# A change to a kernel

A Trainium2 kernel in raw Bass. Each change is traced through the code before it is run; then its result is given, and at the end why.

## The inputs

From the reference program:

~~~python
D_MODEL = 1024
BATCH = 1
SEQ = 512
DEPTH = 1
HEAD_DIM = 64
MIX_WIDTH = D_MODEL
RWKV_WIDTH = MIX_WIDTH // 2
FOX_WIDTH = MIX_WIDTH - RWKV_WIDTH
RWKV_HEADS = RWKV_WIDTH // HEAD_DIM
FOX_HEADS = FOX_WIDTH // HEAD_DIM
DECAY_LORA = 64
AAA_LORA = 64
GATE_LORA = 128
RWKV_IN = 3 * RWKV_WIDTH + DECAY_LORA + AAA_LORA + GATE_LORA
FOX_IN = 3 * FOX_WIDTH + FOX_HEADS
IN_WIDTH = RWKV_IN + FOX_IN
RWKV_SPLITS = [RWKV_WIDTH, 2 * RWKV_WIDTH, 3 * RWKV_WIDTH,
               3 * RWKV_WIDTH + DECAY_LORA, 3 * RWKV_WIDTH + DECAY_LORA + AAA_LORA]
FOX_SPLITS = [FOX_WIDTH, 2 * FOX_WIDTH, 3 * FOX_WIDTH]
Q_BLOCK = 128
N_EXPERTS = 32
TOP_K = 4
D_FF = D_MODEL
MOE_BLOCK = 128
SWIGLU_ALPHA = 1.702
SWIGLU_LIMIT = 7.0
RMS_EPS = 1e-5
RWKV_GN_EPS = 64e-5
kernel_name = "hymba_rwkv7_fox_moe_layer"
_drawn_inputs = setup_inputs
def setup_inputs(seed: int = 0) -> dict:
    key = jax.random.key(seed)
    ks = jax.random.split(key, 25)
    L = DEPTH
    f32 = jnp.float32
    def nrm(k, shape, scale):
        return scale * jax.random.normal(k, shape, f32)
    return {
        "x": jax.random.normal(ks[0], (BATCH, SEQ, D_MODEL), f32),
        "attn_norm_g": 1.0 + nrm(ks[1], (L, D_MODEL), 0.02),
        "w_in": nrm(ks[2], (L, D_MODEL, IN_WIDTH), D_MODEL ** -0.5),
        "rwkv_mu": jax.random.uniform(ks[3], (L, RWKV_IN), f32),
        "rwkv_w0": jax.random.uniform(ks[4], (L, RWKV_WIDTH), f32, -6.0, -0.5),
        "rwkv_w_up": nrm(ks[5], (L, DECAY_LORA, RWKV_WIDTH), 0.5 * DECAY_LORA ** -0.5),
        "rwkv_a0": nrm(ks[6], (L, RWKV_WIDTH), 0.5),
        "rwkv_a_up": nrm(ks[7], (L, AAA_LORA, RWKV_WIDTH), AAA_LORA ** -0.5),
        "rwkv_g_up": nrm(ks[8], (L, GATE_LORA, RWKV_WIDTH), GATE_LORA ** -0.5),
        "rwkv_k_k": 0.85 + nrm(ks[9], (L, RWKV_WIDTH), 0.02),
        "rwkv_k_a": 1.0 + nrm(ks[10], (L, RWKV_WIDTH), 0.02),
        "rwkv_r_k": nrm(ks[11], (L, RWKV_HEADS, HEAD_DIM), 0.1),
        "rwkv_ln_w": 1.0 + nrm(ks[12], (L, RWKV_WIDTH), 0.02),
        "rwkv_ln_b": nrm(ks[13], (L, RWKV_WIDTH), 0.01),
        "fox_f_bias": jax.random.uniform(ks[14], (L, FOX_HEADS), f32, 1.0, 4.0),
        "fox_out_g": 1.0 + nrm(ks[15], (L, FOX_WIDTH), 0.02),
        "w_out": nrm(ks[16], (L, MIX_WIDTH, D_MODEL), MIX_WIDTH ** -0.5),
        "ffn_norm_g": 1.0 + nrm(ks[17], (L, D_MODEL), 0.02),
        "router_w": nrm(ks[18], (L, D_MODEL, N_EXPERTS), D_MODEL ** -0.5),
        "router_b": nrm(ks[19], (L, N_EXPERTS), 0.01),
        "expert_w1": nrm(ks[20], (L, N_EXPERTS, D_MODEL, 2 * D_FF), D_MODEL ** -0.5),
        "expert_b1": nrm(ks[21], (L, N_EXPERTS, 2 * D_FF), 0.01),
        "expert_w2": nrm(ks[22], (L, N_EXPERTS, D_FF, D_MODEL), D_FF ** -0.5),
        "expert_b2": nrm(ks[23], (L, N_EXPERTS, D_MODEL), 0.01),
        "final_norm_g": 1.0 + nrm(ks[24], (D_MODEL,), 0.02),
    }
def setup_inputs(seed=0):
    import zlib
    import numpy as np
    out = dict(_drawn_inputs(seed))
    spreads = {}
    factors = {'rwkv_w_up': 2.772,
     'rwkv_k_k': 3.683,
     'rwkv_ln_w': 3.328,
     'rwkv_ln_b': 6.506,
     'expert_b1': 8.0,
     'expert_b2': 8.0,
     'final_norm_g': 2.852}
    for name, (base, spread) in spreads.items():
        noise = np.random.default_rng([zlib.crc32(name.encode()), seed]).standard_normal(out[name].shape)
        drawn = base * np.exp(spread * noise) if base else spread * noise
        out[name] = __import__('jax').numpy.asarray(drawn.astype(out[name].dtype))
    for name, factor in factors.items():
        out[name] = (out[name] * factor).astype(out[name].dtype)
    return out
~~~

## The kernel

This version passes the check below. Parts that the changes do not touch are left out, as marked.

~~~python
import concourse.bass as bass
from concourse import mybir
from contextlib import ExitStack
# ... lines 4 to 9 stand in the diff
    ALU = mybir.AluOpType
    ACT = mybir.ActivationFunctionType
    AX = mybir.AxisListType.X
    P = 128
    T, D = x.shape[1], x.shape[2]
    TT, KT = T // P, D // P
    H, N = r_k.shape[1], r_k.shape[2]
    HW = H * N
    JT = HW // P
    LORA = w_up.shape[1]
    C = P
    NC = T // C
    MID = C // 2
    FOX0 = 3 * HW + 2 * LORA + g_up.shape[1]
    E, F2 = router_w.shape[2], w1.shape[3]
    FT = F2 // 2 // P
    TOPK = 4
    NS = 96
    EXTRA = -(-T // NS) - 1
    NOVF = 22
    assert NOVF >= T * TOPK // NS and NOVF % 2 == 0
    NB = E + NOVF
# ... lines 32 to 47 stand in the diff
        xs = sb("xs", [P, TT, D])
        hT = sb("hT", [P, KT, T])
        AR = sb("AR", [P, JT, NC, 2 * C])
        BK = sb("BK", [P, JT, NC, 2 * C])
        qk = sb("qk", [P, 2, JT, T])
        shiftbuf = sb("shiftbuf", [P, 2, T + 1])
        def region(t2d, off, size):
            return t2d[:, off:off + size]
        slot_flat = [slots[:, s].rearrange("p k f -> p (k f)") for s in range(CH)]
        S4 = KT * CW
# ... lines 58 to 68 left out
        zrow = aT[:, 2:4, :].rearrange("p j t -> p (j t)")
# ... lines 70 to 105 left out
        ARf = AR[:, :, :, :].rearrange("p j c t -> p (j c t)")
        BKf = BK[:, :, :, :].rearrange("p j c t -> p (j c t)")
        hTf = hT[:, :, :].rearrange("p k t -> p (k t)")
        hrow = region(BKf, 0, 2 * D).rearrange("p (b d) -> p b d", b=2)
# ... lines 110 to 130 stand in the diff
                        ("rk", r_k), ("og", out_g), ("g2", ffn_norm_g)):
            n = 1
            for d in src.shape:
# ... lines 134 to 138 left out
        def vec(nm, j=None):
            a, n = VR[nm]
            return vecT[:, a:a + n] if j is None else vecT[:, a + j:a + j + 1]
        one_minus_ka = vecT[:, vrow:vrow + JT]
        lnw = sb("lnw", [P, HW])
# ... lines 144 to 155 stand in the diff
        stepm = sb("stepm", [P, OFF + T])
# ... lines 157 to 170 left out
        dend = sb("dend", [P, JT, NC])
# ... lines 172 to 178 stand in the diff
        iotaOi = sb("iotaOi", [P, NOVF], i32)
        tokid = sb("tokid", [P, TT], i32)
# ... lines 181 to 195 left out
        slotf = sb("slotf", [P, TT, TOPK])
        sloti = sb("sloti", [P, TT, TOPK], i32)
        ovexp = sb("ovexp", [P, NOVF])
# ... lines 199 to 205 stand in the diff
        bank_free = [sem(f"bank_free{b}") for b in range(8)]
        x_in = [sem(f"x_in{t}") for t in range(TT)]
        vec_in = sem("vec_in")
        bias_in = sem("bias_in")
# ... lines 210 to 250 left out
        slots_ready = sem("slots_ready")
        tables_ready = sem("tables_ready")
        zeros_stored = sem("zeros_stored")
        rows_zeroed = sem("rows_zeroed")
        tokens_stored = sem("tokens_stored")
        idx_in = sem("idx_in")
        h2_stored = [sem(f"h2_stored{t}") for t in range(TT)]
# ... lines 258 to 277 stand in the diff
        gfin_in = sem("gfin_in")
# ... lines 279 to 283 left out
        def put(name, b):
            plan[name] = (b, uses[b])
            uses[b] += 1
        U_ORDER = [12, 13, 14, 15, 0, 1, 2, 3, 4, 5, 6, 7, 8, 9, 10, 11, 16, 17, 18, 19, 20, 21]
        put(("vec",), 0)
# ... lines 289 to 296 stand in the diff
            put(name, nrot % 8)
# ... lines 298 to 310 left out
        for tt in range(TT):
# ... lines 312 to 370 left out
        for tt in range(TT):
            put(("pos", tt), tt % 2)
        def filled(eng, *name):
            b, n = plan[name]
            eng.wait_ge(bank_full[b], n + 1)
        def emptied(eng, *name):
            b, n = plan[name]
# ... lines 378 to 393 stand in the diff
                sp.dma_start(xs[:, tt, :], x[0, tt * P:(tt + 1) * P, :]).then_inc(x_in[tt], 16)
            w_in_v = w_in[0].rearrange("(k p) f -> p k f", p=P)
            for n, ch in enumerate(W_CHUNKS):
                if n >= 2:
                    filled(sp, "u", [m for m in U_ORDER if m // 4 == W_CHUNKS[n - 2]][-1])
                lo = ch * CW
                if ch == 5:
                    sp.dma_start(slots[:, n % 2, :, 0:256], w_in_v[:, :, lo:lo + 256]).then_inc(w_in_loaded[n % 2], 16)
                elif ch == 6:
                    sp.dma_start(slots[:, n % 2], w_in_v[:, :, lo - 256:lo + 256]).then_inc(w_in_loaded[n % 2], 16)
                else:
                    sp.dma_start(slots[:, n % 2], w_in_v[:, :, lo:lo + CW]).then_inc(w_in_loaded[n % 2], 16)
            w_out_v = w_out[0].rearrange("(k p) f -> p k f", p=P)
            for half in range(2):
                if half == 0:
                    filled(sp, "fv", TT - 1)
                else:
                    filled(sp, "XT", TT - 1, LEVELS - 1, 1)
# ... lines 412 to 438 stand in the diff
            for tt in range(TT):
                sp.wait_ge(out_stored[tt], 16)
        @block.gpsimd
        def _(pool):
            steps = [0]
            def step(ins):
                steps[0] += 1
                ins.then_inc(pool_step, 1)
                pool.wait_ge(pool_step, steps[0])
# ... lines 448 to 454 left out
            pool.sem_inc(consts_ready, 1)
# ... lines 456 to 458 left out
            step(nc.gpsimd.memset(blk[N:P, N:P], 1.0))
# ... lines 460 to 466 stand in the diff
            select(identb[:, :], [[-1, P]], ALU.not_equal, 1.0, 0, 1)
# ... lines 468 to 482 left out
            pool.sem_inc(consts_ready, 1)
# ... lines 484 to 486 left out
            step(nc.gpsimd.tensor_copy(iotaE[:, :], iotaEi[:, :]))
# ... lines 488 to 494 stand in the diff
                if kind == "X0" and st[2] == 1 or kind == "P" and st[3] == 1 and st[2] < LEVELS - 1:
# ... lines 496 to 520 left out
            for tt in range(TT):
                pool.wait_ge(slots_ready, tt + 1)
# ... lines 523 to 532 left out
            def gather(b, q, reused=True):
# ... lines 534 to 556 stand in the diff
                    pool.indirect_dma_start(
                        slots[:, tt, 2 * k:2 * k + 2, :].rearrange("p a f -> p (a f)"), None, expert_rows,
                        bass.IndirectOffsetOnAxis(ap=sloti[:, tt, k:k + 1], axis=0)).then_inc(gathered[tt], 16)
        def fox_rms(act, qb):
            act.wait_ge(fox_ms_ready, qb + 1)
            nc.scalar.activation(fst[:, :], fst[:, :], ACT.Sqrt, bias=eps[:, 0:1], scale=1.0 / N).then_inc(fox_rms_ready, 1)
        def fox_out_T(act, qb):
# ... lines 564 to 566 left out
            ins.then_inc(free_of(("foT", qb)), 1)
        @block.scalar
        def _(act):
            at = 0
            for src in (attn_norm_g, mu, w0, a0, k_k, k_a, None, out_g, ffn_norm_g):
                v = r_k[0].rearrange("h n -> (h n)") if src is None else src[0]
                n = v.shape[0] // P
# ... lines 574 to 581 stand in the diff
            act.dma_start(lnw[:, :], ln_w.to_broadcast([P, HW])).then_inc(small_in, 16)
            act.dma_start(lnb[:, :], ln_b.to_broadcast([P, HW])).then_inc(small_in, 16)
            act.dma_start(rw[:, :, :], router_w[0].rearrange("(k p) e -> p k e", p=P)).then_inc(small_in, 16)
            act.dma_start(rb[:, :], router_b.to_broadcast([P, E])).then_inc(small_in, 16)
            act.dma_start(fb[:, :], f_bias.to_broadcast([P, H])).then_inc(small_in, 16)
            steps = [0]
            def step(ins):
                steps[0] += 1
                ins.then_inc(act_step, 1)
                act.wait_ge(act_step, steps[0])
            def root_mean(tt, n, done):
                act.wait_ge(act_sq, n)
                nc.scalar.activation(ss[:, tt:tt + 1], ss[:, tt:tt + 1], ACT.Sqrt, bias=eps[:, 0:1], scale=1.0 / D)\
                    .then_inc(done, 1)
            act.wait_ge(consts_ready, 1)
            for tt in range(TT):
# ... lines 598 to 607 stand in the diff
            for m in U_ORDER:
                filled(act, "u", m)
                src = bank[plan[("u", m)][0]][:, :]
                if m < 14:
                    if nth >= 2:
                        act.wait_ge(mixed, nth - 1)
                    nc.scalar.copy(shiftbuf[:, nth % 2, 1:T + 1], src).then_inc(free_of(("u", m)), 1)
                    nth += 1
                elif m < 18:
                    nc.scalar.mul(qk[:, 0, m - 14, :], src, float(N) ** -0.5).then_inc(free_of(("u", m)), 1)
                else:
                    nc.scalar.copy(qk[:, 1, m - 18, :], src).then_inc(free_of(("u", m)), 1)
                if m == 13:
# ... lines 621 to 623 left out
                    act.sem_inc(lora_ready, 1)
                if m == 3:
                    act.wait_ge(rows_zeroed, 16 * NOVF)
                    for nm, dst, bias in (("z", decay_s, "w0"), ("a", aT, "a0")):
                        for j in range(JT):
                            filled(act, nm, j)
                            nc.scalar.activation(dst[:, j, :], bank[plan[(nm, j)][0]][:, :], ACT.Sigmoid,
                                                 bias=vec(bias, j)).then_inc(free_of((nm, j)), 1)
                if m == 11:
# ... lines 633 to 635 left out
                    for tt in range(TT):
                        filled(act, "g", tt)
                        nc.scalar.copy(G[:, tt, :], bank[plan[("g", tt)][0]][:, :]).then_inc(free_of(("g", tt)), 1)
# ... lines 639 to 673 left out
            for st in rwkv_stages:
# ... lines 675 to 707 left out
                elif kind == "Y":
                    act.wait_ge(gn_var_ready, tt + 1)
                    nc.scalar.activation(gst[:, 1, :], gst[:, 1, :], ACT.Sqrt, bias=eps[:, 1:2], scale=1.0 / N)\
# ... lines 711 to 740 stand in the diff
            npairs = act.value_load(pairs_i[0:1, 0:1], min_val=E // 2, max_val=NB // 2)
            with act.Fori(E // 2, NB // 2) as i:
# ... lines 743 to 748 stand in the diff
                nc.scalar.activation(junk, xs[:, tt, :], ACT.Square, accum_out=ss[:, tt:tt + 1]).then_inc(act_sq, 1)
                root_mean(tt, 2 * TT + tt + 1, normed)
        @block.tensor
        def _(pe):
            def begin(*name):
                b, n = plan[name]
                if n > 0:
                    pe.wait_ge(bank_free[b], n)
                return bank[b]
            def end(ins, *name):
                ins.then_inc(bank_full[plan[name][0]], 1)
# ... lines 760 to 763 left out
            for tt in range(TT):
                pe.wait_ge(hrow_ready, tt + 1)
                for half in range(2):
                    ps = begin("hT", tt, half)
                    for k in range(4):
# ... lines 769 to 786 stand in the diff
            pe.wait_ge(small_in, 16 * 8)
# ... lines 788 to 848 left out
            def scores(i):
                qb, h = units[i]
                j, lo = h // 2, (h % 2) * N
# ... lines 852 to 857 left out
                end(nc.tensor.matmul(ps[:, 0:keys], selh[:, h, :], c3[:, 0:keys], start=False, stop=True), "S", qb, h)
# ... lines 859 to 1061 left out
            def x_transposes(b, q, n):
                pe.wait_ge(xg_loaded[q], n * 16 + 16)
                pe.wait_ge(xt_free, b + 1)
                for k in range(KT):
# ... lines 1066 to 1101 stand in the diff
            with pe.Fori(0, E // 2) as i:
                for q in range(2):
                    block_work(i, q)
            npairs = pe.value_load(pairs_i[0:1, 0:1], min_val=E // 2, max_val=NB // 2)
# ... lines 1106 to 1110 left out
        def _(dve):
            steps = [0]
            def step(ins):
                steps[0] += 1
                ins.then_inc(dve_step, 1)
                dve.wait_ge(dve_step, steps[0])
# ... lines 1117 to 1151 left out
            def mix(nth, m):
# ... lines 1153 to 1155 left out
                if m < 8:
                    dst = (AR if m < 4 else BK)[:, m % 4, :, C:2 * C]
                    cur, prev = (v.rearrange("p (c t) -> p c t", t=C) for v in (cur, prev))
                else:
                    dst = vT[:, m - 8, :] if m < 12 else wa if m == 12 else gl
# ... lines 1161 to 1255 left out
            for st in rwkv_stages:
# ... lines 1257 to 1331 left out
                elif kind == "lg":
                    filled(dve, *st)
                    tensor_tensor(lg[:, tt, :], ps[:, 0:E], rb[:, :], ALU.add).then_inc(free_of(st), 1)
# ... lines 1335 to 1344 left out
            nc.vector.tensor_copy(cnt[:, :], bank[7][:, 0:E]).then_inc(free_of(("cnt",)), 1)
# ... lines 1346 to 1352 left out
            for tt in range(TT):
                filled(dve, "pos", tt)
                nc.vector.tensor_copy(pos[:, :], bank[plan[("pos", tt)][0]][:, 0:E]).then_inc(free_of(("pos", tt)), 1)
# ... lines 1356 to 1359 left out
                first, later, blkid = rt[:, 2, :], rt[:, 3, :], rt[:, 4, :]
                step(tensor_scalar(first, qd[:, :], 0.0, None, ALU.is_equal))
                step(nc.vector.scalar_tensor_tensor(later, qd[:, :], float(E - 1), ovf_base[:, :], ALU.add, ALU.add))
                step(tensor_tensor(blkid, iotaE[:, :], later, ALU.subtract))
                step(tensor_tensor(blkid, blkid, first, ALU.mult))
                step(tensor_tensor(blkid, blkid, later, ALU.add))
                step(tensor_tensor(blkid, blkid, qd[:, :], ALU.subtract))
# ... lines 1367 to 1373 stand in the diff
            step(nc.vector.tensor_copy(pairs_i[:, :], pairs_f[:, 1:2]))
            step(tensor_tensor(ovcmp[:, :, :], ovf_end[:, :].unsqueeze(1).to_broadcast([P, NOVF, E]),
                               iotaO[:, :].unsqueeze(2).to_broadcast([P, NOVF, E]), ALU.is_le))
# ... lines 1377 to 1379 left out
            dve.sem_inc(tables_ready, 1)
            for tt in range(TT):
# ... lines 1382 to 1423 stand in the diff
            npairs = dve.value_load(pairs_i[0:1, 0:1], min_val=E // 2, max_val=NB // 2)
            with dve.Fori(E // 2, NB // 2) as i:
                with dve.If(i < npairs):
# ... lines 1427 to 1430 left out
            for tt in range(TT):
# ... lines 1432 to 1436 left out
                dve.sem_inc(summed, 1)
# ... lines 1438 to 1447 left out
def kernel(**inputs):
# ... lines 1449 to 1454 left out
    for name in _INS:
        a = _np.ascontiguousarray(inputs[name])
        arrays[f"in_{name}_dram"] = a
        args.append(nc.dram_tensor(f"in_{name}_dram", a.shape, _mybir.dt.from_np(a.dtype), kind="ExternalInput").ap())
    for i, (shape, dtype) in enumerate(_OUTS):
        dt = _mybir.dt.from_np(_np.dtype(dtype))
        args.append(nc.dram_tensor(f"out_{i}_dram", shape, dt, kind="ExternalOutput").ap())
# ... lines 1462 to 1465 left out
~~~

## The check

Each version is built for the chip and then run in the instruction-level simulator with its race detector on. The run must end, and the outputs must be finite and agree with the reference within bounds. A version can fail by a data race, a semaphore race, a deadlock, NaN or inf, wrong values, a read of memory that it has not written, or a refusal by the build. The simulator fills memory that was never written with NaN and refuses most reads of bytes that still belong to an earlier tile.

## Change 1, to the kernel above

~~~diff
--- before.py
+++ after.py
@@ -4,6 +4,7 @@
 def hymba_layer(nc, x, attn_norm_g, w_in, mu, w0, w_up, a0, a_up, g_up, k_k, k_a, r_k, ln_w, ln_b,
                 f_bias, out_g, w_out, ffn_norm_g, router_w, router_b, w1, b1, w2, b2, final_norm_g, out):
     f32 = mybir.dt.float32
+    f32r = mybir.dt.float32r
     bf16 = mybir.dt.bfloat16
     i32 = mybir.dt.int32
     u32 = mybir.dt.uint32
@@ -32,16 +33,27 @@
     CH = 6
     CW = 512
     W1C = F2 // CW
+    UNITS = 2 * CH
+    RAW, HI, LO = 6, 4, 3
+    assert 2 * UNITS % RAW == 0 and 2 * UNITS % HI == 0 and 2 * UNITS % LO == 0
+    UNIT_OF = [(c, kh) for c in range(W1C) for kh in range(2)] + [(c, kh) for kh in range(2) for c in range(W1C, CH)]
+    ROWB = NB + 6
+    assert ROWB * NS % P == 0
     KAPPA = 0.6065306597126334
     LEVELS = 7
     RMS_EPS, GN_EPS = 1e-5, 64e-5
-    slot_tokens = nc.dram_tensor("slot_tokens", [(NB + 2) * NS, 1], i32).ap()
+    slot_tokens = nc.dram_tensor("slot_tokens", [ROWB * NS, 1], i32).ap()
     h2_rows = nc.dram_tensor("h2_rows", [T, D], f32).ap()
-    expert_rows = nc.dram_tensor("expert_rows", [NB * NS, D], f32).ap()
+    expert_rows = nc.dram_tensor("expert_rows", [(NB + 1) * NS, D], f32).ap()
     ctx = ExitStack()
     with ctx:
+        end_of = {}
         def sb(name, shape, dt=f32):
-            return ctx.enter_context(nc.sbuf_tensor(name, shape, dt))
+            tensor = ctx.enter_context(nc.sbuf_tensor(name, shape, dt))
+            end_of[name] = nc.sbuf_base
+            return tensor
+        def rounded(name, owner, owner_words, first_word, shape):
+            return nc.alloc_sbuf_tensor_at(name, shape, f32r, offset=end_of[owner] - 4 * (owner_words - first_word))
         def sem(name):
             return ctx.enter_context(nc.semaphore(name))
         slots = sb("slots", [P, CH, KT, CW])
@@ -110,21 +122,27 @@
         junk = region(ARf, 0, D)
         squares = region(BKf, 2 * D, D)
         xg = region(ARf, 0, 2 * D).rearrange("p (b d) -> p b d", b=2)
-        xT = region(ARf, 2048, 2 * KT * NS).rearrange("p (b k s) -> p b k s", b=2, k=KT)
-        hg = region(BKf, 0, 4 * NS).rearrange("p (b i s) -> p b i s", b=2, i=2)
-        hl = region(BKf, 384, 4 * NS).rearrange("p (b i s) -> p b i s", b=2, i=2)
-        hs = region(BKf, 768, 4 * NS).rearrange("p (b i s) -> p b i s", b=2, i=2)
-        hm = region(BKf, 1152, 4 * NS).rearrange("p (b i s) -> p b i s", b=2, i=2)
-        actT = region(BKf, 1536, 2 * FT * NS).rearrange("p (b f s) -> p b f s", b=2, f=FT)
-        oTs = region(BKf, 3072, 8 * NS).rearrange("p (b i s) -> p b i s", b=2, i=4)
+        xTf = region(ARf, 2 * D, KT * NS)
+        act = region(ARf, 2 * D + KT * NS, FT * P)
+        hg, hs, hl = (region(BKf, n * CW, CW).rearrange("p (b s) -> p b s", b=2) for n in range(3))
         ovcmp = region(BKf, 3072, NOVF * E).rearrange("p (o e) -> p o e", e=E)
         rt = region(BKf, 3072 + NOVF * E, 6 * E).rearrange("p (n e) -> p n e", e=E)
+        BW = JT * NC * 2 * C
+        x_hi, x_lo = (rounded(f"x_{nm}", "BK", BW, o, [P, KT, NS]) for nm, o in (("hi", 3 * CW), ("lo", 3 * CW + KT * NS)))
+        a_hi = rounded("a_hi", "BK", BW, 3072, [P, FT, NS])
+        sel = rounded("sel", "BK", BW, 3072 + FT * NS, [2 * E, 2, NS])
+        a_lo = rounded("a_lo", "hT", BW, 3 * D, [P, FT, NS])
+        b2r = rounded("b2r", "hT", BW, 2 * D, [2 * E, D])
+        b1r = rounded("b1r", "qk", BW, 2 * D, [2 * E, F2])
+        raw = [slots[:, 2 + r // 2, r % 2 * 4:r % 2 * 4 + 4, :] for r in range(RAW)]
+        w_hi = [rounded(f"hi{r}", "slots", CH * S4, r * S4 // 2, [P, KT // 2, CW]) for r in range(HI)]
+        w_lo = [rounded(f"lo{r}", "slots", CH * S4, (10 + r) * S4 // 2, [P, KT // 2, CW]) for r in range(2)]
+        w_lo.append(rounded("lo2", "qk", BW, 0, [P, KT // 2, CW]))
         onehot = region(qkf, 0, TT * TOPK * E).rearrange("p (t k e) -> p t k e", t=TT, e=E)
         ob = region(hTf, 0, 2 * D).rearrange("p (b d) -> p b d", b=2)
         gfin = region(hTf, 2048, D)
         outb = [region(hTf, 3072, D), region(hTf, 0, D)]
-        b1rows = region(slot_flat[5], 0, F2)
-        b2rows = region(slot_flat[5], F2, D)
+        biasrows = region(slot_flat[0], 0, F2 + D)
         VR = {}
         vrow = 0
         for nm, src in (("g1", attn_norm_g), ("mu", mu), ("w0", w0), ("a0", a0), ("kk", k_k), ("ka", k_a),
@@ -144,12 +162,9 @@
         lnb = sb("lnb", [P, HW])
         rw = sb("rw", [P, KT, E])
         rb = sb("rb", [P, E])
+        expert_row = sb("expert_row", [2 * E, E])
         fb = sb("fb", [P, H])
         wff = sb("wff", [P, KT, H])
-        b1T = sb("b1T", [P, 2 * FT, E])
-        b2T = sb("b2T", [P, KT, E])
-        b1c = sb("b1c", [P, 2, 2 * FT])
-        b2c = sb("b2c", [P, 2, KT])
         ident = sb("ident", [P, P])
         blk = sb("blk", [P, P])
         OFF = (TT - 1) * P
@@ -172,7 +187,7 @@
         mid = sb("mid", [P, JT, NC])
         bonus = sb("bonus", [P, TT, H])
         gst = sb("gst", [P, 3, H])
-        zero_i = sb("zero_i", [P, (NB + 2) * NS // P + 1], i32)
+        zero_i = sb("zero_i", [P, ROWB * NS // P], i32)
         iotaE = sb("iotaE", [P, E])
         iotaO = sb("iotaO", [P, NOVF])
         iotaEi = sb("iotaEi", [P, E], i32)
@@ -199,7 +214,7 @@
         blkexp = sb("blkexp", [P, NOVF], i32)
         pairs_f = sb("pairs_f", [P, 2])
         pairs_i = sb("pairs_i", [P, 1], i32)
-        idx_all = sb("idx_all", [NS, NB + 2], i32)
+        idx_all = sb("idx_all", [NS, ROWB], i32)
         idx = sb("idx", [NS, 2], i32)
         bank = [ctx.enter_context(nc.psum_tensor(f"bank{b}", [P, 512], f32)) for b in range(8)]
         bank_full = [sem(f"bank_full{b}") for b in range(8)]
@@ -258,20 +273,24 @@
         idx_copied = sem("idx_copied")
         waited = sem("waited")
         xg_loaded = [sem(f"xg_loaded{q}") for q in range(2)]
-        w_loaded = [sem(f"w_loaded{c}") for c in range(CH)]
+        raw_loaded = [sem(f"raw_loaded{r}") for r in range(RAW)]
+        hi_ready = sem("hi_ready")
+        lo_ready = [sem(f"lo_ready{n}") for n in range(2)]
+        unit_used = sem("unit_used")
+        bias_split = sem("bias_split")
         xt_full = sem("xt_full")
         xt_free = sem("xt_free")
-        hid_full = [sem(f"hid_full{p}") for p in range(2)]
+        x_hi_ready = sem("x_hi_ready")
+        x_lo_ready = sem("x_lo_ready")
+        sel_set = sem("sel_set")
         hid_free = [sem(f"hid_free{p}") for p in range(2)]
-        bias_ready = sem("bias_ready")
         glu_ready = sem("glu_ready")
         sig_ready = sem("sig_ready")
         lin_ready = sem("lin_ready")
-        swi_ready = sem("swi_ready")
         act_ready = sem("act_ready")
-        ot_full = [sem(f"ot_full{p}") for p in range(2)]
-        ot_free = [sem(f"ot_free{p}") for p in range(2)]
-        y_full = [sem(f"y_full{p}") for p in range(2)]
+        at_full = sem("at_full")
+        a_hi_ready = sem("a_hi_ready")
+        a_lo_ready = sem("a_lo_ready")
         y_free = [sem(f"y_free{p}") for p in range(2)]
         store_done = [sem(f"store_done{q}") for q in range(2)]
         gathered = [sem(f"gathered{t}") for t in range(TT)]
@@ -289,8 +308,6 @@
         for tt in range(TT):
             for half in range(2):
                 put(("hT", tt, half), (1 + 2 * tt + half) % 4)
-        put(("b1",), 4)
-        put(("b2",), 5)
         nrot = 0
         def rot(name):
             nonlocal nrot
@@ -378,16 +395,25 @@
             eng.wait_ge(bank_free[b], n + 1)
         def free_of(name):
             return bank_free[plan[name][0]]
-        def every_other(ap, s):
-            return ap.rearrange("p (f s) -> p f s", s=2)[:, :, s]
+        def by_gpsimd(n):
+            return n % 3 == 1
+        def low_part(i, n):
+            m = 2 * UNITS // 3 * i
+            if by_gpsimd(n):
+                return lo_ready[1], m + (n // 3 + 1 + RAW // 3)
+            return lo_ready[0], m * 2 + (n // 3 * 2 + 1 + (n % 3 == 2) + RAW // 3 * 2)
+        def wait_used(eng, i, n):
+            eng.wait_ge(unit_used, i * (2 * UNITS) + (n + 1 + HI))
         block = ctx.enter_context(nc.Block())
         W_CHUNKS = [3, 0, 1, 2, 4, 5, 6]
         W1_T = w1[0].rearrange("e (k p) f -> p e k f", p=P)
         W2_T = w2[0].rearrange("e (k p) f -> p e k f", p=P)
-        def load_expert_chunk(eng, e, c):
+        def load_unit(eng, e, n):
+            c, kh = UNIT_OF[n % UNITS]
             src, off = (W1_T, c * CW) if c < W1C else (W2_T, (c - W1C) * CW)
-            eng.dma_start(slots[:, c], src[:, bass.ds(e, 1), :, off:off + CW].rearrange("p a k f -> p (a k) f"))\
-               .then_inc(w_loaded[c], 16)
+            k = slice(kh * KT // 2, (kh + 1) * KT // 2)
+            eng.dma_start(raw[n % RAW], src[:, bass.ds(e, 1), k, off:off + CW].rearrange("p a k f -> p (a k) f"))\
+               .then_inc(raw_loaded[n % RAW], 16)
         @block.sync
         def _(sp):
             for tt in range(TT):
@@ -412,27 +438,29 @@
                 sp.dma_start(slots[:, half], w_out_v[:, :, half * CW:(half + 1) * CW]).then_inc(w_out_loaded[half], 16)
             filled(sp, "yT", TT - 1)
             emptied(sp, "Y", TT - 1)
-            for c in range(2, CH):
-                load_expert_chunk(sp, 0, c)
-            for c in range(2):
-                filled(sp, "o", TT - 1, c)
-                load_expert_chunk(sp, 0, c)
-            def next_expert(b, e):
-                for c in range(CH):
-                    if c < W1C:
-                        sp.wait_ge(hid_full[c % 2], b * 2 + (c // 2 - 1))
-                    else:
-                        sp.wait_ge(ot_full[c - W1C], b)
-                    load_expert_chunk(sp, e, c)
-            with sp.Fori(1, E) as b:
-                next_expert(b, b)
+            for n in range(RAW):
+                load_unit(sp, 0, n)
+            filled(sp, "o", TT - 1, 0)
+            for g in range(2):
+                sp.dma_start(biasrows[g * E:(g + 1) * E, 0:F2], b1[0]).then_inc(bias_in, 16)
+                sp.dma_start(biasrows[g * E:(g + 1) * E, F2:F2 + D], b2[0]).then_inc(bias_in, 16)
+            def next_units(i, q, e, first=0):
+                for u in range(first, UNITS):
+                    n = q * UNITS + u
+                    sp.wait_ge(*low_part(i, n - RAW))
+                    load_unit(sp, e, n)
+            next_units(0, 0, 0, RAW)
+            next_units(0, 1, 1)
+            with sp.Fori(1, E // 2) as i:
+                for q in range(2):
+                    next_units(i, q, i * 2 + q)
             sp.wait_ge(tables_ready, 1)
             npairs = sp.value_load(pairs_i[0:1, 0:1], min_val=E // 2, max_val=NB // 2)
             with sp.Fori(E // 2, NB // 2) as i:
                 with sp.If(i < npairs):
                     for q in range(2):
                         e = sp.value_load(blkexp[0:1, bass.ds(i * 2 + (q - E), 1)], min_val=0, max_val=E - 1)
-                        next_expert(i * 2 + q, e)
+                        next_units(i, q, e)
             for tt in range(TT):
                 sp.wait_ge(out_ready, tt + 1)
                 sp.dma_start(out[0, tt * P:(tt + 1) * P, :], outb[tt % 2]).then_inc(out_stored[tt], 16)
@@ -460,7 +488,7 @@
             pool.sem_inc(consts_ready, 1)
             step(nc.gpsimd.memset(zrow, 0.0))
             for o in range(NOVF):
-                pool.dma_start(expert_rows[(E + o) * NS:(E + o + 1) * NS, :], zrow[0:NS, :]).then_inc(rows_zeroed, 16)
+                pool.dma_start(expert_rows[(E + o + 1) * NS:(E + o + 2) * NS, :], zrow[0:NS, :]).then_inc(rows_zeroed, 16)
             step(nc.gpsimd.memset(stepm[:, :], 1.0))
             select(stepm[:, :], [[1, OFF + T]], ALU.is_ge, 0.0, -OFF, -1)
             step(nc.gpsimd.memset(identb[:, :], 0.0))
@@ -488,7 +516,7 @@
             step(nc.gpsimd.tensor_copy(iotaO[:, :], iotaOi[:, :]))
             step(nc.gpsimd.memset(zero_i[:, :], 0))
             pool.sem_inc(consts_ready, 1)
-            nrow = (NB + 2) * NS // P
+            nrow = ROWB * NS // P
             pool.dma_start(slot_tokens.rearrange("(p n) a -> p (n a)", p=P), zero_i[:, 0:nrow]).then_inc(zeros_stored, 16)
             for st in rwkv_stages:
                 kind, tt = st[0], st[1]
@@ -534,23 +562,37 @@
                 if reused:
                     pool.wait_ge(xt_full, b)
                     pool.sem_inc(waited, 1)
-                nc.gpsimd.tensor_copy(idx[:, q:q + 1], idx_all[:, bass.ds(b, 1)]).then_inc(idx_copied, 1)
+                nc.gpsimd.tensor_copy(idx[:, q:q + 1], idx_all[:, bass.ds(b + 1, 1)]).then_inc(idx_copied, 1)
                 pool.wait_ge(idx_copied, b + 1)
                 pool.sem_inc(waited, 1)
                 pool.indirect_dma_start(xg[0:NS, q, :], None, h2_rows,
                                         bass.IndirectOffsetOnAxis(ap=idx[:, q:q + 1], axis=0))\
                     .then_inc(xg_loaded[q], 16)
+            def low_parts(i, n):
+                wait_used(pool, i, n - LO)
+                pool.wait_ge(hi_ready, i * (2 * UNITS) + (n + 1))
+                nc.gpsimd.tensor_tensor(w_lo[n % LO][:, :, :], raw[n % RAW], w_hi[n % HI][:, :, :], ALU.subtract)\
+                    .then_inc(lo_ready[1], 1)
+            def block_work(i, q):
+                for u in range(UNITS):
+                    n = q * UNITS + u
+                    if by_gpsimd(n):
+                        low_parts(i, n)
+                    if u == 1:
+                        gather(i * 2 + (q + 1), 1 - q)
             gather(0, 0, False)
+            pool.sem_inc(lo_ready[1], RAW // 3)
+            pool.wait_ge(bias_split, 1)
             with pool.Fori(0, E // 2) as i:
-                gather(i * 2 + 1, 1)
-                gather(i * 2 + 2, 0)
+                for q in range(2):
+                    block_work(i, q)
             npairs = pool.value_load(pairs_i[0:1, 0:1], min_val=E // 2, max_val=NB // 2)
             with pool.Fori(E // 2, NB // 2) as i:
                 with pool.If(i < npairs):
-                    gather(i * 2 + 1, 1)
-                    gather(i * 2 + 2, 0)
+                    for q in range(2):
+                        block_work(i, q)
             for q in range(2):
-                pool.wait_ge(store_done[q], npairs * 16 + 16)
+                pool.wait_ge(store_done[q], npairs * 16 + (16 + 16 * q))
             pool.sem_inc(waited, 1)
             for tt in range(TT):
                 for k in range(TOPK):
@@ -574,8 +616,6 @@
                 act.dma_start(vec_rows[at:at + n, :], v.rearrange("(j p) -> j p", p=P)).then_inc(vec_in, 16)
                 at += n
             act.dma_start(wff[:, :, :], w_in[0, :, w_in.shape[2] - H:].rearrange("(k p) f -> p k f", p=P)).then_inc(ff_in, 16)
-            act.dma_start(b1rows[0:E, :], b1[0]).then_inc(bias_in, 16)
-            act.dma_start(b2rows[0:E, :], b2[0]).then_inc(bias_in, 16)
             act.dma_start(lora_up[0:LORA, :], w_up[0]).then_inc(small_in, 16)
             act.dma_start(lora_up[LORA:P, :], a_up[0]).then_inc(small_in, 16)
             act.dma_start(gup, g_up[0]).then_inc(small_in, 16)
@@ -598,10 +638,6 @@
                 act.wait_ge(x_in[tt], 16)
                 nc.scalar.activation(junk, xs[:, tt, :], ACT.Square, accum_out=ss[:, tt:tt + 1]).then_inc(act_sq, 1)
                 root_mean(tt, tt + 1, sumsq_ready)
-            filled(act, "b1")
-            nc.scalar.copy(b1T[:, :, :], bank[4][:, 0:2 * FT * E].rearrange("p (j e) -> p j e", e=E)).then_inc(free_of(("b1",)), 1)
-            filled(act, "b2")
-            nc.scalar.copy(b2T[:, :, :], bank[5][:, 0:KT * E].rearrange("p (j e) -> p j e", e=E)).then_inc(free_of(("b2",)), 1)
             act.wait_ge(vec_ready, 1)
             act.wait_ge(consts_ready, 3)
             nth = 0
@@ -711,30 +747,50 @@
                         .then_inc(gn_std_ready, 1)
                 elif kind == "yT":
                     move(st, hT[:, 0:JT, tt * P:(tt + 1) * P], ps.rearrange("p (j t) -> p j t", j=JT))
+            act.wait_ge(bias_in, 64)
+            act.wait_ge(tables_ready, 1)
+            nc.scalar.copy(b1r[:, :], biasrows[0:2 * E, 0:F2])
+            nc.scalar.copy(b2r[:, :], biasrows[0:2 * E, F2:F2 + D]).then_inc(bias_split, 1)
+            def high_part(i, n):
+                r = n % RAW
+                act.wait_ge(raw_loaded[r], i * (2 * UNITS // RAW * 16) + (n // RAW + 1) * 16)
+                wait_used(act, i, n - HI)
+                nc.scalar.copy(w_hi[n % HI][:, :, :], raw[r]).then_inc(hi_ready, 1)
+            def x_high(b):
+                act.wait_ge(xt_free, b + 2)
+                nc.scalar.copy(x_hi[:, :, :], xTf.rearrange("p (k s) -> p k s", k=KT)).then_inc(x_hi_ready, 1)
+            def act_high(b, c):
+                act.wait_ge(at_full, b * W1C + (c + 1))
+                o = c // 2 * 2 * NS
+                nc.scalar.copy(a_hi[:, 2 * c:2 * c + 2, :], bank[4 + c % 2][:, o:o + 2 * NS].rearrange("p (f s) -> p f s", f=2))\
+                    .then_inc(a_hi_ready, 1)
+            def store_previous(i, q):
+                b = i * 2 + q
+                act.wait_ge(store_done[1 - q], i * 16 + 16)
+                wait_used(act, i, q * UNITS - 1)
+                for h in range(2):
+                    nc.scalar.copy(ob[0:NS, 1 - q, h * CW:(h + 1) * CW], bank[6 + h][0:NS, :]).then_inc(y_free[h], 1)
+                for h in range(2):
+                    act.wait_ge(y_free[h], b + 1)
+                act.dma_start(expert_rows[bass.ds(b * NS, NS), :], ob[0:NS, 1 - q, :]).then_inc(store_done[1 - q], 16)
             def block_work(i, q):
                 b = i * 2 + q
-                for c in range(W1C):
-                    act.wait_ge(glu_ready, b * W1C + (c + 1))
-                    nc.scalar.activation(hs[:, c % 2], hg[:, c % 2], ACT.Sigmoid, scale=1.702).then_inc(sig_ready, 1)
-                act.wait_ge(bias_ready, b + 1)
-                for h in range(2):
-                    act.wait_ge(ot_full[h], b + 1)
-                    for t in range(4):
-                        ins = nc.scalar.activation(oTs[:, h, t], bank[4 + h][:, t * NS:(t + 1) * NS], ACT.Identity,
-                                                   bias=b2c[:, q, 4 * h + t:4 * h + t + 1])
-                    ins.then_inc(ot_free[h], 1)
-                act.wait_ge(store_done[q], i * 16 + 16)
-                for h in range(2):
-                    act.wait_ge(y_full[h], b + 1)
-                    nc.scalar.copy(ob[0:NS, q, h * CW:(h + 1) * CW], bank[6 + h][0:NS, :]).then_inc(y_free[h], 1)
-                for h in range(2):
-                    act.wait_ge(y_free[h], b + 2)
-                act.dma_start(expert_rows[bass.ds(b * NS, NS), :], ob[0:NS, q, :]).then_inc(store_done[q], 16)
-            act.wait_ge(tables_ready, 1)
+                for u in range(UNITS):
+                    high_part(i, q * UNITS + u)
+                    if u == 3:
+                        store_previous(i, q)
+                    if u in (5, 7, 9, 11):
+                        c = (u - 5) // 2
+                        act.wait_ge(glu_ready, b * W1C + (c + 1))
+                        nc.scalar.activation(hs[0:NS, c % 2], hg[0:NS, c % 2], ACT.Sigmoid, scale=1.702).then_inc(sig_ready, 1)
+                    if u in (8, 10, 11):
+                        act_high(b, {8: 0, 10: 1, 11: 2}[u])
+                x_high(b + 1)
+                act_high(b, 3)
+            act.wait_ge(bias_split, 2)
             for q in range(2):
-                act.sem_inc(ot_free[q], 1)
-                act.sem_inc(y_free[q], 1)
                 act.sem_inc(store_done[q], 16)
+            x_high(0)
             with act.Fori(0, E // 2) as i:
                 for q in range(2):
                     block_work(i, q)
@@ -743,6 +799,7 @@
                 with act.If(i < npairs):
                     for q in range(2):
                         block_work(i, q)
+            store_previous(npairs, 0)
             act.dma_start(gfin, final_norm_g.rearrange("(a d) -> a d", a=1).to_broadcast([P, D])).then_inc(gfin_in, 16)
             for tt in range(TT):
                 act.wait_ge(summed, tt + 1)
@@ -769,18 +826,6 @@
                         o = (half * 4 + k) * P
                         ins = nc.tensor.transpose(ps[:, k * P:(k + 1) * P], hrow[:, tt % 2, o:o + P], ident[:, :])
                     end(ins, "hT", tt, half)
-            pe.wait_ge(bias_in, 32)
-            ps = begin("b1")
-            for j in range(FT):
-                for s in range(2):
-                    n = 2 * j + s
-                    ins = nc.tensor.transpose(ps[:, n * E:(n + 1) * E], every_other(b1rows[0:E, 2 * j * P:2 * (j + 1) * P], s),
-                                              ident[0:E, 0:E])
-            end(ins, "b1")
-            ps = begin("b2")
-            for j in range(KT):
-                ins = nc.tensor.transpose(ps[:, j * E:(j + 1) * E], b2rows[0:E, j * P:(j + 1) * P], ident[0:E, 0:E])
-            end(ins, "b2")
             for tt in range(TT):
                 emptied(pe, "hT", tt, 0)
                 emptied(pe, "hT", tt, 1)
@@ -1066,36 +1111,52 @@
                     ins = nc.tensor.transpose(bank[k // 4][:, (k % 4) * NS:(k % 4 + 1) * NS],
                                               xg[0:NS, q, k * P:(k + 1) * P], ident[0:NS, 0:NS])
                 ins.then_inc(xt_full, 1)
+            def unit(i, q, u, bank_, x_of, midway=None):
+                n = q * UNITS + u
+                c, kh = UNIT_OF[u]
+                pe.wait_ge(*low_part(i, n))
+                if kh == 0:
+                    bias = b1r[:, c * CW:(c + 1) * CW] if c < W1C else b2r[:, (c - W1C) * CW:(c - W1C + 1) * CW]
+                    nc.tensor.matmul(bank_[0:NS, :], sel[:, q, :], bias, start=True, stop=False)
+                for k in range(KT // 2):
+                    x_h, x_l = (x[:, kh * KT // 2 + k, :] for x in x_of)
+                    w_h, w_l = w_hi[n % HI][:, k, :], w_lo[n % LO][:, k, :]
+                    last = kh == 1 and k == KT // 2 - 1
+                    nc.tensor.matmul(bank_[0:NS, :], x_h, w_l, start=False, stop=False)
+                    nc.tensor.matmul(bank_[0:NS, :], x_h, w_h, start=False, stop=False)
+                    ins = nc.tensor.matmul(bank_[0:NS, :], x_l, w_h, start=False, stop=last)
+                    if k == 1 and midway:
+                        midway()
+                ins.then_inc(unit_used, 1)
+            def act_transposes(b, c):
+                pe.wait_ge(act_ready, b * W1C + (c + 1))
+                if c >= 2:
+                    pe.wait_ge(a_lo_ready, b * W1C + (c - 1))
+                for f in range(2):
+                    o = (c // 2 * 2 + f) * NS
+                    ins = nc.tensor.transpose(bank[4 + c % 2][:, o:o + NS], act[0:NS, (2 * c + f) * P:(2 * c + f + 1) * P],
+                                              ident[0:NS, 0:NS])
+                ins.then_inc(at_full, 1)
             def block_work(i, q):
                 b = i * 2 + q
-                pe.wait_ge(xt_free, b + 2)
+                pe.wait_ge(x_lo_ready, b + 1)
+                pe.wait_ge(sel_set, b + 1)
                 for c in range(W1C):
-                    pe.wait_ge(w_loaded[c], b * 16 + 16)
                     pe.wait_ge(hid_free[c % 2], b * 2 + (c // 2 + 1))
-                    for t in range(2):
-                        for s in range(2):
-                            o = (2 * t + s) * NS
-                            for k in range(KT):
-                                ins = nc.tensor.matmul(bank[2 + c % 2][:, o:o + NS], every_other(slots[:, c, k, 2 * t * P:2 * (t + 1) * P], s),
-                                                       xT[:, q, k, :], start=(k == 0), stop=(k == KT - 1))
-                    ins.then_inc(hid_full[c % 2], 1)
+                    for kh in range(2):
+                        unit(i, q, 2 * c + kh, bank[2 + c % 2], (x_hi, x_lo))
+                    if c > 0:
+                        act_transposes(b, c - 1)
+                for h in range(2):
+                    pe.wait_ge(y_free[h], b + 1)
+                pe.wait_ge(a_lo_ready, b * W1C + 2)
+                unit(i, q, 8, bank[6], (a_hi, a_lo))
                 x_transposes(b + 1, 1 - q, i + q)
-                pe.wait_ge(act_ready, b * W1C + W1C)
-                for h in range(2):
-                    pe.wait_ge(w_loaded[W1C + h], b * 16 + 16)
-                    pe.wait_ge(ot_free[h], b + 1)
-                    for t in range(4):
-                        for f in range(FT):
-                            ins = nc.tensor.matmul(bank[4 + h][:, t * NS:(t + 1) * NS],
-                                                   slots[:, W1C + h, f, t * P:(t + 1) * P], actT[:, q, f, :],
-                                                   start=(f == 0), stop=(f == FT - 1))
-                    ins.then_inc(ot_full[h], 1)
-                for h in range(2):
-                    pe.wait_ge(ot_free[h], b + 2)
-                    pe.wait_ge(y_free[h], b + 1)
-                    for t in range(4):
-                        ins = nc.tensor.transpose(bank[6 + h][0:NS, t * P:(t + 1) * P], oTs[:, h, t, :], ident[:, :])
-                    ins.then_inc(y_full[h], 1)
+                unit(i, q, 9, bank[7], (a_hi, a_lo), midway=lambda: act_transposes(b, 3))
+                pe.wait_ge(a_lo_ready, b * W1C + 4)
+                unit(i, q, 10, bank[6], (a_hi, a_lo))
+                unit(i, q, 11, bank[7], (a_hi, a_lo))
+            pe.sem_inc(unit_used, HI)
             pe.sem_inc(xt_full, 1)
             x_transposes(0, 0, 0)
             pe.wait_ge(tables_ready, 1)
@@ -1367,7 +1428,7 @@
                 step(nc.vector.scalar_tensor_tensor(slotm[:, :], blkid, float(NS), pos[:, :], ALU.mult, ALU.add))
                 step(tensor_tensor(slotk[:, :, :], onehot[:, tt], slotm[:, :].unsqueeze(1).to_broadcast([P, TOPK, E]), ALU.mult))
                 step(nc.vector.tensor_reduce(slotf[:, tt, :], slotk[:, :, :], AX, ALU.add))
-                nc.vector.tensor_copy(sloti[:, tt, :], slotf[:, tt, :]).then_inc(slots_ready, 1)
+                tensor_scalar(sloti[:, tt, :], slotf[:, tt, :], float(NS), None, ALU.add).then_inc(slots_ready, 1)
             step(tensor_scalar(rt[:, 1, 0:NOVF // 2], iotaO[:, 0:NOVF // 2], 2.0, ovf_end[:, E - 1:E], ALU.mult, ALU.is_lt))
             step(nc.vector.tensor_reduce(pairs_f[:, 0:1], rt[:, 1, 0:NOVF // 2], AX, ALU.add))
             step(tensor_scalar(pairs_f[:, 1:2], pairs_f[:, 0:1], float(E // 2), None, ALU.add))
@@ -1382,42 +1443,65 @@
                 dve.wait_ge(gates_ready, tt + 1)
                 step(nc.vector.reciprocal(gsum[:, tt:tt + 1], gsum[:, tt:tt + 1]))
                 step(tensor_scalar(gate[:, tt, :], gate[:, tt, :], gsum[:, tt:tt + 1], None, ALU.mult))
+            dve.wait_ge(bias_split, 1)
+            for dst, o, w in ((b1r, 0, F2), (b2r, F2, D)):
+                ins = tensor_tensor(dst[E:2 * E, :], biasrows[E:2 * E, o:o + w], dst[E:2 * E, :], ALU.subtract)
+            ins.then_inc(bias_split, 1)
+            step(tensor_tensor(expert_row[:, :], ident[0:2 * E, 0:E], ident[0:2 * E, E:2 * E], ALU.add))
             for tt in range(TT):
                 dve.wait_ge(h2_stored[tt], 16)
-            def take_x(b, q):
+            def take_x(b):
                 dve.wait_ge(xt_full, b + 2)
                 for half in range(2):
-                    ins = tensor_tensor(xT[:, q, half * 4:half * 4 + 4, :],
+                    ins = tensor_tensor(xTf.rearrange("p (k s) -> p k s", k=KT)[:, half * 4:half * 4 + 4, :],
                                         bank[half][:, 0:4 * NS].rearrange("p (k s) -> p k s", k=4),
                                         vec("g2")[:, half * 4:half * 4 + 4].unsqueeze(2).to_broadcast([P, 4, NS]), ALU.mult)
                 ins.then_inc(xt_free, 1)
+                dve.wait_ge(xt_free, b + 2)
+                dve.wait_ge(x_hi_ready, b + 1)
+                tensor_tensor(x_lo[:, :, :], xTf.rearrange("p (k s) -> p k s", k=KT), x_hi[:, :, :], ALU.subtract)\
+                    .then_inc(x_lo_ready, 1)
+            def act_low(b, c):
+                dve.wait_ge(a_hi_ready, b * W1C + (c + 1))
+                o = c // 2 * 2 * NS
+                tensor_tensor(a_lo[:, 2 * c:2 * c + 2, :], bank[4 + c % 2][:, o:o + 2 * NS].rearrange("p (f s) -> p f s", f=2),
+                              a_hi[:, 2 * c:2 * c + 2, :], ALU.subtract).then_inc(a_lo_ready, 1)
+            def swiglu(i, q, c):
+                b, p = i * 2 + q, c % 2
+                wait_used(dve, i, q * UNITS + 2 * c + 1)
+                pairs = bank[2 + p][0:NS, :].rearrange("p (f s) -> p f s", s=2)
+                tensor_scalar(hg[0:NS, p], pairs[:, :, 0], 7.0, None, ALU.min).then_inc(glu_ready, 1)
+                tensor_scalar(hl[0:NS, p], pairs[:, :, 1], 7.0, -7.0, ALU.min, ALU.max).then_inc(hid_free[p], 1)
+                dve.wait_ge(glu_ready, b * W1C + (c + 1))
+                dve.wait_ge(hid_free[p], b * 2 + (c // 2 + 2))
+                step_(nc.vector.scalar_tensor_tensor(hl[0:NS, p], hl[0:NS, p], 1.0, hg[0:NS, p], ALU.add, ALU.mult), b, c)
+                dve.wait_ge(sig_ready, b * W1C + (c + 1))
+                tensor_tensor(act[0:NS, c * CW // 2:(c + 1) * CW // 2], hl[0:NS, p], hs[0:NS, p], ALU.mult).then_inc(act_ready, 1)
+            def step_(ins, b, c):
+                ins.then_inc(lin_ready, 1)
+                dve.wait_ge(lin_ready, b * W1C + (c + 1))
             def block_work(i, q, e):
                 b = i * 2 + q
-                nc.vector.tensor_copy(b1c[:, q, :].unsqueeze(2), b1T[:, :, bass.ds(e, 1)])
-                nc.vector.tensor_copy(b2c[:, q, :].unsqueeze(2), b2T[:, :, bass.ds(e, 1)]).then_inc(bias_ready, 1)
-                dve.wait_ge(bias_ready, b + 1)
-                for c in range(W1C):
-                    p, n = c % 2, b * 2 + c // 2
-                    dve.wait_ge(hid_full[p], n + 1)
-                    for s, dst, done in ((0, hg, glu_ready), (1, hl, hid_free[p])):
-                        for t in range(2):
-                            o = (2 * t + s) * NS
-                            v = 2 * (2 * c + t) + s
-                            ins = tensor_scalar(dst[:, p, t], bank[2 + p][:, o:o + NS], b1c[:, q, v:v + 1], 7.0,
-                                                ALU.add, ALU.min)
-                        ins.then_inc(done, 1)
-                    dve.wait_ge(hid_free[p], n + 2)
-                    tensor_scalar(hm[:, p], hl[:, p], -7.0, 1.0, ALU.max, ALU.add).then_inc(lin_ready, 1)
-                    dve.wait_ge(sig_ready, b * W1C + (c + 1))
-                    tensor_tensor(hg[:, p], hg[:, p], hs[:, p], ALU.mult).then_inc(swi_ready, 1)
-                    dve.wait_ge(lin_ready, b * W1C + (c + 1))
-                    dve.wait_ge(swi_ready, b * W1C + (c + 1))
-                    tensor_tensor(actT[:, q, 2 * c:2 * c + 2, :], hg[:, p], hm[:, p], ALU.mult).then_inc(act_ready, 1)
-                take_x(b + 1, 1 - q)
+                nc.vector.tensor_copy(sel[:, q, :].unsqueeze(2), expert_row[:, bass.ds(e, 1)].unsqueeze(1).to_broadcast([2 * E, NS, 1]))\
+                    .then_inc(sel_set, 1)
+                for u in range(UNITS):
+                    n = q * UNITS + u
+                    if not by_gpsimd(n):
+                        wait_used(dve, i, n - LO)
+                        dve.wait_ge(hi_ready, i * (2 * UNITS) + (n + 1))
+                        tensor_tensor(w_lo[n % LO][:, :, :], raw[n % RAW], w_hi[n % HI][:, :, :], ALU.subtract)\
+                            .then_inc(lo_ready[0], 1)
+                    if u in (4, 6, 8, 10):
+                        swiglu(i, q, (u - 4) // 2)
+                    if u in (7, 9, 11):
+                        act_low(b, (u - 7) // 2)
+                take_x(b + 1)
+                act_low(b, 3)
             dve.sem_inc(xt_free, 1)
             for p in range(2):
                 dve.sem_inc(hid_free[p], 1)
-            take_x(0, 0)
+            dve.sem_inc(lo_ready[0], RAW // 3 * 2)
+            take_x(0)
             with dve.Fori(0, E // 2) as i:
                 for q in range(2):
                     block_work(i, q, i * 2 + q)
~~~

### Trace

1. The diff, hunk by hunk.
- Constants: `f32r`, UNITS=12, RAW=6, HI=4, LO=3, ROWB=60; `slot_tokens` has 5760 rows, `expert_rows` has 55·96 rows.
- `sb` records `end_of`; `rounded` places f32r tensors over existing ones.
- New views `xTf`, `act`, `hg/hs/hl`, `raw`; new f32r tensors `x_hi/x_lo`, `a_hi/a_lo`, `sel`, `b1r`, `b2r`, `w_hi`, `w_lo`; `biasrows` in slot 0.
- `expert_row` is added; `b1T`, `b2T`, `b1c`, `b2c` and the plan entries on banks 4 and 5 go.
- New semaphores: `raw_loaded`, `hi_ready`, `lo_ready`, `unit_used`, `bias_split`, `x_hi_ready`, `x_lo_ready`, `sel_set`, `at_full`, `a_hi_ready`, `a_lo_ready`.
- SP loads half-K units and the biases. Pool shifts rows by one block and computes every third low part.
- ACT makes the high parts and stores the previous block. PE runs three matmuls per k. DVE makes low parts, SwiGLU and `sel`; `sloti` gains +NS.

2. Placement, in words per partition, with BW=4·4·256=4096 and S4=4096.
- BK: `hg/hs/hl` 0–1536, `x_hi` 1536–2304, `x_lo` 2304–3072, `a_hi` 3072–3840, `sel` 3840–4032. `ovcmp` and `rt` span 3072–3968 under `a_hi` and `sel`.
- hT: `ob` 0–2048, `b2r` 2048–3072 (under `gfin`), `a_lo` 3072–3840 (under `outb[0]`).
- qk: `lo2` 0–2048 (over `onehot` 0–512), `b1r` 2048–4096.
- slots, in halves of 2048: `w_hi` 0–3, `raw` 4–9, `w_lo` 10–11; `biasrows` 0–3072 lies under `w_hi[0..1]`.
- AR: `xg` 0–2048, `xTf` to 2816, `act` to 3840.

The regions live inside the loop are disjoint. The offsets assume `nc.sbuf_base` is the end of the newest tensor; the Trainium skill does not say.

3. Hand-overs of aliased bytes. `w_hi[0]` is first written after `act.wait_ge(bias_split, 2)`, which follows DVE's last read of `biasrows`. `b1r` and `b2r` are written after `tables_ready`, behind the out-projection that reads hT. `w_hi[2..3]` cover `slots[:,1]`, also read by that projection, and are written later still. `sel` is written on DVE after the stepped `rt` and `ovcmp` work. Pool's first write of `lo2` (n=... `n%3==2` is DVE's, so DVE itself) follows the stepped reads of `onehot`. `gfin` is loaded after `store_previous(npairs,0)` has waited on the last `unit_used`. Each hand-over has a wait.

4. `low_part` counts. With m=8i, Pool owns n=1,4,…,22 (8 a trip, seed 2) and DVE owns 16 (seed 4). n=0 needs 5, n=2 needs 0+1+1+4=6, n=3 needs 7, n=1 needs 3 on `lo_ready[1]`. SP at n=6 waits on unit 0 before it reloads `raw[0]`. At i=1, n=0 it asks for n=−6: 16−4+1+4=17, the 13th DVE part; the DVE units 0,2,3,…,18 make unit 18 the 13th. For n=−5: 8−2+1+2=9, the 7th Pool part, unit 19. The low part follows `hi_ready`, so both readers of the raw slot are done. `raw_loaded`: 64i+(n//6+1)·16, four loads per slot a trip; one load in flight per slot.

5. `unit_used`, seed 4. `wait_used(n)` needs 24i+n+5. ACT waits on n−4 before rewriting `w_hi[n%4]`, DVE and Pool on n−3 before `w_lo[n%3]`. Matmuls complete in program order according to the Trainium skill's page "TensorE: Matmul & The Clock Gate", so the last matmul's increment covers the unit.

6. Is there a cycle in one block? ACT u=3 stores after the previous unit 11. DVE `swiglu(0)` at u=4 waits on unit 1 and on `sig_ready`. ACT's sigmoid comes after `high_part(5)`, which needs unit 1 only. PE `act_transposes(0)` follows unit 3. Unit 4 (Pool) needs hi 4 and `hid_free[0]`≥2b+2, raised inside `swiglu(0)`. `swiglu(1)` at u=6 needs unit 3 and the sigmoid at ACT u=7, which needs unit 3. DVE u=7 `act_low(0)` needs `act_high(0)` at ACT u=8, which needs unit 4 and `at_full` 1. PE unit 5 needs DVE low 5, which precedes. Unit 6 low precedes `swiglu(1)`. `swiglu(2)` at u=8 needs unit 5 and ACT u=9 (unit 5). DVE u=9 `act_low(1)` needs ACT u=10: unit 6 and transposes(1), which follow unit 5. `swiglu(3)` needs unit 7 and ACT u=11 (unit 7). PE transposes(2) follow unit 7, then unit 8 needs `a_lo_ready` 4b+2. Transposes(3) midway need `act_ready` from `swiglu(3)`. `take_x(b+1)`, `x_high`, `act_high(3)`, `act_low(3)` then release unit 10. The chain runs forward.

7. PSUM banks 4 and 5. Transposes c≥2 wait for `a_lo_ready` of c−2, the same bank's last reader; ACT reads before DVE through `a_hi_ready`. In the next block c=0 follows PE's wait for 4b+4. Banks 6/7: PE waits `y_free` b+1, raised by `store_previous` of block b. Each group opens with the `sel` matmul and `start=True` in its own bank. At b=0 ACT copies banks 6 and 7 into junk row block 0. Bank 7 rows were filled by `cnt`, and whether bank 6 was wholly written lies in omitted lines. ACT reaches it after `tables_ready`.

8. `x_hi` reuse. `x_high(b+1)` waits `xt_free` b+3, behind `x_transposes(b+1)`, which PE issues after units 0–8. `xTf` is rewritten after `x_lo` of the last block; DVE has meanwhile passed its own `lin_ready` waits, and ACT's read is covered by `x_hi_ready`. `sel[:,q]` was last read at unit 9 of block b−2; DVE has since waited on later units. `act` columns are rewritten after `a_hi_ready` waits behind their transposes. `hs` is rewritten behind `glu_ready` of c+2, which DVE raises after its read.

9. `store_done`, seed 16. Block b stores on `[1−q]` after waiting 16i+16. Semaphore 1 gets stores at q=0: before trip i it holds 16+16i. Semaphore 0 holds 16+16i before its q=1 store. Finals: npairs·16+16 on 0, and +32 on 1 with the trailing store, as Pool waits. Result of block b−1 lands at rows b·NS, matching `sloti`+NS, `idx_all[b+1]` and the zeroed rows (E+o+1). The largest column read is 54+1=55<60. 5760/128=45 rows in `zero_i`.

10. Operands and values. DVE's bias subtract has both inputs at partition 32. `expert_row[p,e]` is 1 at p=e and p=e+32, so the bias enters as hi+lo. ACT's copy into `b1r` carries no increment; the `b2r` copy behind it does, on a FIFO queue. SwiGLU: `min(g,7)`, clip to ±7, `(hl+1)·hg·sigmoid`, with even columns as gate, as before. Every f32r operand is written by an engine under its f32r name; no DMA targets one. Whether DVE and GpSimd may read and write f32r, the Trainium skill does not say. The removed `pe.wait_ge(bias_in, 32)` is replaced by a single wait at 64.

11. No count, cycle or index failed. Open points are f32r acceptance by the build, the meaning of `sbuf_base`, and the junk read of bank 6 at block 0. The riskiest new access is the overwrite of `biasrows` by `w_hi[0]`, closed by `act.wait_ge(bias_split, 2)`. The version is expected to pass.

Verdict before the run: it passes the check (chance of passing: 62 in 100).

### Result

The version passed the check.

## Why change 1 passed

A near version failed with a data race:

~~~text
PsumBankConflict: PSUM bank conflict (core 0): PE WRITE(bank4) and the earlier Activation READ(bank4) both use PSUM bank 4, partitions 0-31, and nothing orders them: the earlier instruction is Activation instruction #264 and engine PE is only synchronized with Activation instructions through #262.
Prior Instruction I-1798 : ACT TensorCopy wait:S[at_full]>=R[Activation_tmp_1772] out=[dt.float32r@a_hi_51_set:[[768, 128], [1, 192]]] in=[dt.float32@bank4_set:[[512, 128], [1, 192]]]  update:S[a_hi_ready]++1
[cut]
~~~

From that version to this one:

~~~diff
--- before.py
+++ after.py
@@ -762,6 +762,6 @@
             def act_high(b, c):
                 act.wait_ge(at_full, b * W1C + (c + 1))
-                o = c % 2 * 2 * NS
-                nc.scalar.copy(a_hi[:, 2 * c:2 * c + 2, :], bank[4 + c // 2][:, o:o + 2 * NS].rearrange("p (f s) -> p f s", f=2))\
+                o = c // 2 * 2 * NS
+                nc.scalar.copy(a_hi[:, 2 * c:2 * c + 2, :], bank[4 + c % 2][:, o:o + 2 * NS].rearrange("p (f s) -> p f s", f=2))\
                     .then_inc(a_hi_ready, 1)
             def store_previous(i, q):
@@ -1131,7 +1131,9 @@
             def act_transposes(b, c):
                 pe.wait_ge(act_ready, b * W1C + (c + 1))
+                if c >= 2:
+                    pe.wait_ge(a_lo_ready, b * W1C + (c - 1))
                 for f in range(2):
-                    o = (c % 2 * 2 + f) * NS
-                    ins = nc.tensor.transpose(bank[4 + c // 2][:, o:o + NS], act[0:NS, (2 * c + f) * P:(2 * c + f + 1) * P],
+                    o = (c // 2 * 2 + f) * NS
+                    ins = nc.tensor.transpose(bank[4 + c % 2][:, o:o + NS], act[0:NS, (2 * c + f) * P:(2 * c + f + 1) * P],
                                               ident[0:NS, 0:NS])
                 ins.then_inc(at_full, 1)
@@ -1462,6 +1464,6 @@
             def act_low(b, c):
                 dve.wait_ge(a_hi_ready, b * W1C + (c + 1))
-                o = c % 2 * 2 * NS
-                tensor_tensor(a_lo[:, 2 * c:2 * c + 2, :], bank[4 + c // 2][:, o:o + 2 * NS].rearrange("p (f s) -> p f s", f=2),
+                o = c // 2 * 2 * NS
+                tensor_tensor(a_lo[:, 2 * c:2 * c + 2, :], bank[4 + c % 2][:, o:o + 2 * NS].rearrange("p (f s) -> p f s", f=2),
                               a_hi[:, 2 * c:2 * c + 2, :], ALU.subtract).then_inc(a_lo_ready, 1)
             def swiglu(i, q, c):
~~~

The weak place is the traffic on banks 4 and 5, where PE transposes `act`, ACT reads the result into `a_hi` and DVE reads it again into `a_lo`. The deciding rule is in the Trainium skill's page "PSUM — Partial Sum Buffer": two engines on one bank × quadrant collide even at disjoint columns. The message applies the same rule.

The near version used `bank[4 + c // 2]`, so chunks 0 and 1 shared bank 4, at columns 0–191 and 192–383. PE waited only for `act_ready`, which for chunk 1 follows ACT's sigmoid at u=7, while `act_high(b, 0)` runs at u=8. The message names I-1798, a 192-column ACT read of bank4 into `a_hi`; the PE write is likely `act_transposes(b, 1)`.

This version uses `bank[4 + c % 2]`, so neighbouring chunks sit in different banks. A bank is reused at c=2 and c=3, behind `pe.wait_ge(a_lo_ready, b * W1C + (c - 1))`, which needs 4b+1 and 4b+2: `act_low` of chunks 0 and 1. `act_low` waits on `a_hi_ready`, so ACT's read is covered too. Chunks 0 and 1 of the next block follow `pe.wait_ge(a_lo_ready, b * W1C + 4)`. A run on the chip: not run.

The trace in hindsight. Step 7 decided it, with the `a_lo_ready` waits on banks 4 and 5; step 11 named `biasrows` as riskiest instead.

Step 6 says `high_part(5)` "needs unit 1 only"; it also waits on `raw_loaded[5]`, 16 in block 0. Step 7 says "Bank 7 rows were filled by `cnt`"; the printed line reads `bank[7][:, 0:E]`, 32 of the 512 columns that `store_previous` copies.

Step 2 assumed the meaning of `nc.sbuf_base`. Step 3's order behind the out-projection and step 7's fill of banks 6 and 7 rested on left-out lines. The pass shows that the build accepts the f32r operands and that the placement and the block-0 copy clear the check in the simulator.

To carry over. When PE writes chunks into a PSUM bank that ACT and DVE read back in a pipeline, list the bank of each chunk and find the wait between a chunk's last reader and the next PE write to that bank; different columns of one bank give no separation.
